# Relative-position bias table: set up in the first phase through a small DRAM buffer, with per-head DRAM expansion during the GDN phase

A Trainium2 kernel in Tile, reviewed for correctness before it was run.

## The reference

~~~python
import math
import jax, jax.numpy as jnp
from jax import lax
import numpy as np
D_MODEL = 2048
BATCH = 1
SEQ = 512
DEPTH = 1
DEC_BATCH = 1
DEC_SEQ = 64
PAST_LEN = 1024
CHUNK = 64
GDN_HEADS = 16
GDN_DK = 128
GDN_DV = 128
GDN_WIDTH = GDN_HEADS * GDN_DV
CONV_W = 4
CONV_CH = 2 * GDN_HEADS * GDN_DK + GDN_WIDTH
ATT_HEADS = 16
KV_HEADS = 2
HEAD_DIM = 128
ATT_WIDTH = ATT_HEADS * HEAD_DIM
IDX_HEADS = 16
IDX_DIM = 64
TOPK_MAX = 256
Q_BLOCK = 128
REL_BUCKETS = 32
REL_MAX_DIST = 128
EPS = 1e-6
IN_SIZES = (CONV_CH, GDN_WIDTH, GDN_HEADS, GDN_HEADS,
            ATT_WIDTH, KV_HEADS * HEAD_DIM, KV_HEADS * HEAD_DIM, ATT_WIDTH,
            IDX_HEADS * IDX_DIM, IDX_DIM, IDX_HEADS,
            D_MODEL, D_MODEL)
IN_DIM = sum(IN_SIZES)
kernel_name = 'hybrid_gdn_dsa_stream_step'
def rmsnorm(x, w):
    xf = x.astype(jnp.float32)
    y = xf * lax.rsqrt(jnp.mean(xf * xf, axis=-1, keepdims=True) + EPS)
    return (y * w.astype(jnp.float32)).astype(x.dtype)
def l2norm(x):
    return x * lax.rsqrt(jnp.sum(x * x, axis=-1, keepdims=True) + EPS)
def causal_conv(x, prev, w):
    xp = jnp.concatenate([prev.astype(x.dtype), x], axis=1)
    T = x.shape[1]
    y = xp[:, 0:T] * w[0]
    for j in range(1, CONV_W):
        y = y + xp[:, j:j + T] * w[j]
    return y, xp[:, -(CONV_W - 1):]
def rel_bucket(rel):
    nb = REL_BUCKETS // 2
    max_exact = nb // 2
    n = jnp.abs(rel)
    nf = jnp.maximum(n, 1).astype(jnp.float32)
    large = max_exact + (jnp.log(nf / max_exact) / math.log(REL_MAX_DIST / max_exact)
                         * (nb - max_exact)).astype(jnp.int32)
    large = jnp.minimum(large, nb - 1)
    return jnp.where(rel > 0, nb, 0) + jnp.where(n < max_exact, n, large)
def gated_delta_rule(q, k, v, g, beta, S0):
    B, T, H, DK = q.shape
    C = min(CHUNK, T)
    N = T // C
    def chunks(a):
        a = a.reshape((B, N, C, H) + a.shape[3:])
        return jnp.moveaxis(a, (1, 3), (0, 2))
    q, k, v, g, beta = chunks(q), chunks(k), chunks(v), chunks(g), chunks(beta)
    gc = jnp.cumsum(g, axis=-1)
    idx = jnp.arange(C)
    tril = idx[:, None] >= idx[None, :]
    strict = idx[:, None] > idx[None, :]
    decay = jnp.exp(jnp.where(tril, gc[..., :, None] - gc[..., None, :], -jnp.inf))
    kb = k * beta[..., None]
    A = jnp.where(strict, jnp.einsum('nbhid,nbhjd->nbhij', kb, k) * decay, 0.0)
    eye = jnp.eye(C, dtype=jnp.float32)
    Tm = lax.linalg.triangular_solve(eye + A, jnp.broadcast_to(eye, A.shape),
                                     left_side=True, lower=True, unit_diagonal=True)
    u = jnp.einsum('nbhij,nbhjd->nbhid', Tm, v * beta[..., None])
    w = jnp.einsum('nbhij,nbhjd->nbhid', Tm, kb * jnp.exp(gc)[..., None])
    qk = jnp.einsum('nbhid,nbhjd->nbhij', q, k) * decay
    q_dec = q * jnp.exp(gc)[..., None]
    k_dec = k * jnp.exp(gc[..., -1:] - gc)[..., None]
    g_last = jnp.exp(gc[..., -1])
    def step(S, xs):
        u_i, w_i, qk_i, qd_i, kd_i, gl_i = xs
        v_new = u_i - jnp.einsum('bhcd,bhde->bhce', w_i, S)
        o_i = jnp.einsum('bhcd,bhde->bhce', qd_i, S) + jnp.einsum('bhij,bhje->bhie', qk_i, v_new)
        S = S * gl_i[..., None, None] + jnp.einsum('bhcd,bhce->bhde', kd_i, v_new)
        return S, o_i
    S, o = lax.scan(step, S0, (u, w, qk, q_dec, k_dec, g_last))
    o = jnp.moveaxis(o, (0, 2), (1, 3)).reshape(B, T, H, -1)
    return o, S
def sparse_attention(q, qi, wi, q_pos, K, V, KI, topk, rel_bias):
    B, Tq = q.shape[:2]
    L = K.shape[1]
    k_pos = jnp.arange(L)
    dots = jnp.einsum('bthd,bsd->bths', qi.astype(jnp.float32), KI.astype(jnp.float32))
    score = jnp.einsum('bth,bths->bts', wi.astype(jnp.float32), jax.nn.relu(dots))
    visible = (k_pos[None, :] // CHUNK) <= (q_pos[:, None] // CHUNK)
    score = jnp.where(visible[None], score, -jnp.inf)
    top_val, top_idx = lax.top_k(score, topk)
    valid = jnp.isfinite(top_val)
    Ks = jax.vmap(lambda kb, ib: kb[ib])(K, top_idx)
    Vs = jax.vmap(lambda vb, ib: vb[ib])(V, top_idx)
    G = ATT_HEADS // KV_HEADS
    qg = q.reshape(B, Tq, KV_HEADS, G, HEAD_DIM)
    logits = jnp.einsum('btngd,btsnd->btngs', qg, Ks).astype(jnp.float32) * (HEAD_DIM ** -0.5)
    rel = top_idx - q_pos[None, :, None]
    bias = rel_bias[rel_bucket(rel)].astype(jnp.float32)
    bias = jnp.moveaxis(bias.reshape(B, Tq, topk, KV_HEADS, G), 2, 4)
    logits = jnp.where(valid[:, :, None, None, :], logits + bias, -jnp.inf)
    p = jax.nn.softmax(logits, axis=-1).astype(V.dtype)
    o = jnp.einsum('btngs,btsnd->btngd', p, Vs)
    return o.reshape(B, Tq, ATT_WIDTH)
def trunk_layer(x, c, conv_prev, S0, past, norm_w, w_ada, b_ada, w_in, w_conv, a_log, dt_bias,
                gdn_norm_w, w_branch_a, w_branch_b, w_out, rel_bias):
    B, T, _ = x.shape
    shift, scale, gate = jnp.split(jax.nn.silu(c) @ w_ada + b_ada, 3, axis=-1)
    h = rmsnorm(x, norm_w) * (1.0 + scale[:, None]) + shift[:, None]
    proj = h @ w_in
    (qkv_a, z_a, b_a, a_a, q_b, k_b, v_b, z_b, q_i, k_i, w_i, gl_a, gl_b) = jnp.split(
        proj, np.cumsum(IN_SIZES)[:-1].tolist(), axis=-1)
    conv_out, conv_new = causal_conv(qkv_a, conv_prev, w_conv)
    conv_out = jax.nn.silu(conv_out).astype(jnp.float32)
    qa, ka, va = jnp.split(conv_out, [GDN_HEADS * GDN_DK, 2 * GDN_HEADS * GDN_DK], axis=-1)
    qa = l2norm(qa.reshape(B, T, GDN_HEADS, GDN_DK)) * (GDN_DK ** -0.5)
    ka = l2norm(ka.reshape(B, T, GDN_HEADS, GDN_DK))
    va = va.reshape(B, T, GDN_HEADS, GDN_DV)
    beta = jax.nn.sigmoid(b_a.astype(jnp.float32))
    g = -jnp.exp(a_log.astype(jnp.float32)) * jax.nn.softplus(a_a.astype(jnp.float32) + dt_bias.astype(jnp.float32))
    o_a, S_new = gated_delta_rule(qa, ka, va, g, beta, S0.astype(jnp.float32))
    o_a = rmsnorm(o_a, gdn_norm_w) * jax.nn.silu(z_a.astype(jnp.float32)).reshape(B, T, GDN_HEADS, GDN_DV)
    y_a = o_a.reshape(B, T, GDN_WIDTH).astype(x.dtype) @ w_branch_a
    q_b = q_b.reshape(B, T, ATT_HEADS, HEAD_DIM)
    k_b = k_b.reshape(B, T, KV_HEADS, HEAD_DIM)
    v_b = v_b.reshape(B, T, KV_HEADS, HEAD_DIM)
    q_i = q_i.reshape(B, T, IDX_HEADS, IDX_DIM)
    w_i = w_i * ((IDX_HEADS ** -0.5) * (IDX_DIM ** -0.5))
    if past is None:
        K, V, KI = k_b, v_b, k_i
        topk = min(TOPK_MAX, K.shape[1] // 4)
        qb = min(Q_BLOCK, T)
        nblk = T // qb
        def blk(a):
            return jnp.moveaxis(a.reshape((B, nblk, qb) + a.shape[2:]), 1, 0)
        pos = jnp.arange(T).reshape(nblk, qb)
        o_b = lax.map(lambda xs: sparse_attention(xs[0], xs[1], xs[2], xs[3], K, V, KI, topk, rel_bias),
                      (blk(q_b), blk(q_i), blk(w_i), pos))
        o_b = jnp.moveaxis(o_b, 0, 1).reshape(B, T, ATT_WIDTH)
    else:
        k_past, v_past, ki_past = past
        P = k_past.shape[1]
        K = jnp.concatenate([k_past.astype(k_b.dtype), k_b], axis=1)
        V = jnp.concatenate([v_past.astype(v_b.dtype), v_b], axis=1)
        KI = jnp.concatenate([ki_past.astype(k_i.dtype), k_i], axis=1)
        topk = min(TOPK_MAX, K.shape[1] // 4)
        o_b = sparse_attention(q_b, q_i, w_i, P + jnp.arange(T), K, V, KI, topk, rel_bias)
    y_b = (o_b * jax.nn.silu(z_b)) @ w_branch_b
    merged = jax.nn.sigmoid(gl_a) * y_a + jax.nn.sigmoid(gl_b) * y_b
    x = x + gate[:, None] * (merged @ w_out)
    return x, (k_b, v_b, k_i, S_new, conv_new)
def setup_inputs(seed: int = 0) -> dict:
    key = jax.random.key(seed)
    ks = jax.random.split(key, 24)
    f32 = jnp.float32
    def nrm(k, shape, s):
        return jax.random.normal(k, shape, f32) * s
    dt = jnp.exp(jax.random.uniform(ks[15], (DEPTH, GDN_HEADS), f32, math.log(1e-3), math.log(1e-1)))
    return {
        'x_prompt': nrm(ks[0], (BATCH, SEQ, D_MODEL), 1.0),
        'x_sample': nrm(ks[1], (DEC_BATCH, DEC_SEQ, D_MODEL), 1.0),
        'c_prompt': nrm(ks[2], (BATCH, D_MODEL), 1.0),
        'c_sample': nrm(ks[3], (DEC_BATCH, D_MODEL), 1.0),
        'cache_k': nrm(ks[4], (DEPTH, DEC_BATCH, PAST_LEN, KV_HEADS, HEAD_DIM), 1.0),
        'cache_v': nrm(ks[5], (DEPTH, DEC_BATCH, PAST_LEN, KV_HEADS, HEAD_DIM), 1.0),
        'cache_idx_k': nrm(ks[6], (DEPTH, DEC_BATCH, PAST_LEN, IDX_DIM), 1.0),
        'state_gdn': nrm(ks[7], (DEPTH, DEC_BATCH, GDN_HEADS, GDN_DK, GDN_DV), 0.1),
        'state_conv': nrm(ks[8], (DEPTH, DEC_BATCH, CONV_W - 1, CONV_CH), 1.0),
        'norm_w': 1.0 + nrm(ks[9], (DEPTH, D_MODEL), 0.02),
        'w_ada': nrm(ks[10], (DEPTH, D_MODEL, 3 * D_MODEL), 0.5 * D_MODEL ** -0.5),
        'b_ada': nrm(ks[11], (DEPTH, 3 * D_MODEL), 0.02),
        'w_in': nrm(ks[12], (DEPTH, D_MODEL, IN_DIM), D_MODEL ** -0.5),
        'w_conv': nrm(ks[13], (DEPTH, CONV_W, CONV_CH), CONV_W ** -0.5),
        'a_log': jnp.log(jax.random.uniform(ks[14], (DEPTH, GDN_HEADS), f32, 1.0, 16.0)),
        'dt_bias': dt + jnp.log(-jnp.expm1(-dt)),
        'gdn_norm_w': 1.0 + nrm(ks[16], (DEPTH, GDN_DV), 0.02),
        'w_branch_a': nrm(ks[17], (DEPTH, GDN_WIDTH, D_MODEL), GDN_WIDTH ** -0.5),
        'w_branch_b': nrm(ks[18], (DEPTH, ATT_WIDTH, D_MODEL), ATT_WIDTH ** -0.5),
        'w_out': nrm(ks[19], (DEPTH, D_MODEL, D_MODEL), D_MODEL ** -0.5),
        'rel_bias': nrm(ks[20], (REL_BUCKETS, ATT_HEADS), 0.5),
        'final_norm_w': 1.0 + nrm(ks[21], (D_MODEL,), 0.02),
    }
def reference(x_prompt, x_sample, c_prompt, c_sample, cache_k, cache_v, cache_idx_k, state_gdn, state_conv,
              norm_w, w_ada, b_ada, w_in, w_conv, a_log, dt_bias, gdn_norm_w, w_branch_a, w_branch_b,
              w_out, rel_bias, final_norm_w):
    xp, xs = x_prompt, x_sample
    new_p, new_s = [], []
    for l in range(DEPTH):
        lw = (norm_w[l], w_ada[l], b_ada[l], w_in[l], w_conv[l], a_log[l], dt_bias[l], gdn_norm_w[l],
              w_branch_a[l], w_branch_b[l], w_out[l], rel_bias)
        Bp = xp.shape[0]
        conv0 = jnp.zeros((Bp, CONV_W - 1, CONV_CH), xp.dtype)
        S0 = jnp.zeros((Bp, GDN_HEADS, GDN_DK, GDN_DV), jnp.float32)
        xp, sp = trunk_layer(xp, c_prompt, conv0, S0, None, *lw)
        xs, ss = trunk_layer(xs, c_sample, state_conv[l], state_gdn[l],
                             (cache_k[l], cache_v[l], cache_idx_k[l]), *lw)
        new_p.append(sp)
        new_s.append(ss)
    y_prompt = rmsnorm(xp, final_norm_w)
    y_sample = rmsnorm(xs, final_norm_w)
    new_k_prompt = jnp.stack([s[0] for s in new_p])
    new_v_prompt = jnp.stack([s[1] for s in new_p])
    new_idx_k_prompt = jnp.stack([s[2] for s in new_p])
    new_gdn_prompt = jnp.stack([s[3] for s in new_p])
    new_conv_prompt = jnp.stack([s[4] for s in new_p])
    new_k_sample = jnp.stack([s[0] for s in new_s])
    new_v_sample = jnp.stack([s[1] for s in new_s])
    new_idx_k_sample = jnp.stack([s[2] for s in new_s])
    new_gdn_sample = jnp.stack([s[3] for s in new_s])
    new_conv_sample = jnp.stack([s[4] for s in new_s])
    return (y_prompt, y_sample, new_k_prompt, new_v_prompt, new_idx_k_prompt, new_gdn_prompt, new_conv_prompt,
            new_k_sample, new_v_sample, new_idx_k_sample, new_gdn_sample, new_conv_sample)
_drawn_inputs = setup_inputs
def setup_inputs(seed=0):
    import zlib
    import numpy as np
    out = dict(_drawn_inputs(seed))
    spreads = {}
    factors = {'cache_k': 6.431,
     'cache_v': 5.317,
     'cache_idx_k': 6.13,
     'gdn_norm_w': 8.0,
     'rel_bias': 7.501,
     'final_norm_w': 2.764}
    for name, (base, spread) in spreads.items():
        noise = np.random.default_rng([zlib.crc32(name.encode()), seed]).standard_normal(out[name].shape)
        drawn = base * np.exp(spread * noise) if base else spread * noise
        out[name] = __import__('jax').numpy.asarray(drawn.astype(out[name].dtype))
    for name, factor in factors.items():
        out[name] = (out[name] * factor).astype(out[name].dtype)
    return out
~~~

## The kernel before

This version passed the check below.

Parts that the change does not touch are left out, as marked.

~~~python
import math
from contextlib import ExitStack
import concourse.bass as bass
import concourse.tile as tile
from concourse import mybir
F32 = mybir.dt.float32
F32R = mybir.dt.float32r
I32 = mybir.dt.int32
AF = mybir.ActivationFunctionType
ALU = mybir.AluOpType
AX = mybir.AxisListType
PSUM = bass.MemoryType.PSUM
DRAM = bass.MemoryType.DRAM
D = 2048
KO = 16
TP = 512
TS = 64
T = 576
TX = 579
TXP = 643
TC = 640
PAST = 1024
NS = 1088
H = 16
EPS = 1e-6
NEG = -1e30
MARK = -3e38
O_QA, O_ZA, O_BA, O_QB, O_KB, O_VB, O_ZB, O_QI, O_KI, O_GA, O_GB = (
# ... lines 29 to 46 left out
class Plan:
    LAT = {"pe": 300, "dve": 350, "act": 350, "pool": 300}
# ... lines 49 to 93 left out
    def account_pe(self, out, ins, cost):
# ... lines 95 to 99 left out
        self.ready[out.name], self.by[out.name] = self.pe + self.LAT["pe"], "pe"
    def spawn(self, gen):
        t = Task(gen)
        t.due = self.pe
# ... lines 104 to 136 left out
    def bank(self, pool, key, n, name, count=1):
# ... lines 138 to 143 left out
        t = [pool.tile([128, 512], F32, tag=key, name=f"{name}_{x}") for x in range(count)]
# ... lines 145 to 156 left out
    def use(self, key, task):
        self.users.setdefault(key, []).append(task)
        return task
    def wait(self, *ts):
        while not all(t.done for t in ts):
            yield 200
class Kern(Plan):
# ... lines 164 to 188 left out
    def rsqrt(self, pool, x, shape, tag):
        V = self.V
        v = pool.tile(shape, I32, tag=tag + "v", name=tag + "v")
        t = pool.tile(shape, F32, tag=tag + "t", name=tag + "t")
# ... lines 193 to 207 left out
    def load(self, n):
# ... lines 209 to 212 left out
        raw = d["raw"] = self.wp.tile([128, 2048], F32, tag="wraw", name=f"wraw{n}")
# ... lines 214 to 218 left out
    def split(self, n, q, of=4, eng=None):
# ... lines 220 to 222 left out
        if q == 0:
            d["hi"] = self.wp.tile([128, 2048], F32R, tag="whi", name=f"whi{n}")
            d["lo"] = self.wp.tile([128, 2048], F32R, tag="wlo", name=f"wlo{n}")
# ... lines 226 to 252 left out
    def run_tile(self, n):
# ... lines 254 to 264 left out
        for part in range(2):
            for s in range(2):
                if not part:
                    ps[s] = self.pm.tile([128, 512], F32, tag="mm", name=f"mm{n}_{s}")
# ... lines 269 to 271 left out
    def run_last(self, n):
        hook = lambda i: self.split(n + 1, (i - 4) // 8) if i in (4, 12, 20, 28) else None
        for s in range(2):
            for t in (n, n + 1):
                ps = self.pm.tile([128, 512], F32, tag="mm", name=f"mm{t}_{s}")
# ... lines 277 to 279 left out
    def consts(self, ctx):
        nc, tc, i = self.nc, self.tc, self.i
        cp = self.cp = ctx.enter_context(tc.tile_pool(name="cp", bufs=1))
        self.ident = cp.tile([128, 128], F32, name="ident")
        self.A.dma_start(self.ident, i["k_ident"])
        self.mE = cp.tile([128, 2, 128], F32, name="mE")
        self.ones = cp.tile([128, 1], F32, name="ones")
        self.V.memset(self.ones, 1.0)
        self.pm = ctx.enter_context(tc.tile_pool(name="pm", bufs=3, space=PSUM))
        self.px = ctx.enter_context(tc.tile_pool(name="px", bufs=2, space=PSUM))
        self.pc = ctx.enter_context(tc.tile_pool(name="pc", bufs=2, space=PSUM))
        self.po = ctx.enter_context(tc.tile_pool(name="po", bufs=1, space=PSUM))
        self.dp = ctx.enter_context(tc.tile_pool(name="dp", bufs=1, space=DRAM))
        dt = self.dp.tile
        self.d_g = dt([16, TX], F32, name="d_g")
        self.d_kT = dt([2, 128, T], F32, name="d_kT")
        self.d_v = dt([T, 256], F32, name="d_v")
        self.d_oa = dt([H, 128, T], F32, name="d_oa")
        self.d_za = dt([H, 128, T], F32, name="d_za")
        self.d_gb = dt([H, 128, T], F32, name="d_gb")
        self.d_t = dt([2, KO, 128, T], F32, name="d_t")
        self.d_ya = dt([KO, 128, T], F32, name="d_ya")
        self.d_F = dt([16, 128, 384], F32, name="d_F")
        self.d_D = [dt([128, T], F32, name=f"d_D{e}") for e in range(2)]
    def tr(self, name):
        return self.bank(self.px, "tr", 2, name)
    def tp(self, name):
        return self.bank(self.pc, "pc", 2, name)
    def now(self, gen):
        try:
            while True:
                c = next(gen)
                self.pe += c
        except StopIteration as e:
            return e.value
    def rows_load(self, pool, parts, name, q):
        n = sum(p.shape[0] for p in parts)
        r = pool.tile([n, 128], F32, name="rows" + name, bufs=1)
# ... lines 318 to 330 left out
    def small_vectors(self, pool, rows):
        cp, V, A = self.cp, self.V, self.A
        ra, w0, w1, s0, s1 = rows
        v = cp.tile([128, 65], F32, name="veca")
# ... lines 335 to 337 left out
        self.cw = cp.tile([128, 4, 48], F32, name="cw")
# ... lines 339 to 341 left out
        self.cst = cp.tile([128, 3, 48], F32, name="cst")
# ... lines 343 to 345 left out
        self.newc = cp.tile([128, 6, 48], F32, name="newc")
    def c_vectors(self, pool, cr):
        V, A = self.V, self.A
        ct = pool.tile([128, T], F32, tag="ht", name="ctanh", bufs=3)[:32, :128]
# ... lines 350 to 354 left out
        self.cs = self.cp.tile([128, KO, 2], F32, name="cs")
        V.tensor_copy(self.cs, ps[:, :32].rearrange("p (s k) -> p k s", s=2))
        cz = pool.tile([128, KO, 32], F32, name="cz", bufs=1)
        V.memset(cz, 0.0)
        V.tensor_copy(cz[:, :, 0:2], self.cs)
        sel = pool.tile([96, 2], F32, name="sel", bufs=1)
# ... lines 361 to 363 left out
    def start(self, ctx, hctx):
        nc, tc, i, A, V, G, S = self.nc, self.tc, self.i, self.A, self.V, self.G, self.S
        hp = hctx.enter_context(tc.tile_pool(name="hp", bufs=1))
        hh = hp.tile([128, KO, T], F32R, name="hh")
        hl = hp.tile([128, KO, T], F32R, name="hl")
        self.h = (hh, hl)
        self.wp = ctx.enter_context(tc.tile_pool(name="wp", bufs=2, side="right"))
        r = lambda a: a.rearrange("o (n p) -> (o n) p", p=128)
        with tc.tile_pool(name="x0", bufs=2, side="right", reuse_waits="tile") as xp:
# ... lines 373 to 375 left out
            def load(m):
                if 2 * m < len(order):
                    g, w, c = order[2 * m]
                    col = 2048 * w + 512 * g
                    raws[m] = xp.tile([128, 2, 512], F32, tag="ada", name=f"wa{m}", bufs=8)
# ... lines 381 to 385 left out
            for t in range(5):
                xs.append(xp.tile([128, D if t < 4 else D // 2], F32, name=f"x{t}", bufs=1))
# ... lines 388 to 403 left out
            ss = xp.tile([128, 6], F32, name="ss", bufs=1)
            V.memset(ss, 1.0)
            s16 = xp.tile([128, 5, 8], F32, name="s16", bufs=1)
            fill, acc, mod = [], {}, {}
            def square(t, q):
                scr = xp.tile([128, T], F32, tag="ht", name=f"sq{t}{q}", bufs=3)
# ... lines 410 to 427 left out
            def fin(g, w):
                row = xp.tile([96, T], F32, tag="ht", name=f"row{g}{w}", bufs=3)
                V.tensor_copy(row[:, :512], acc[g, w][:96, :])
                def f():
# ... lines 432 to 434 left out
                    m = mod[g, w] = xp.tile([128, 4, 2], F32, tag=f"mod{w}", name=f"mod{g}{w}")
                    b = self.bada[:, 16 * w + 4 * g:16 * w + 4 * g + 4]
                    V.tensor_tensor(m, ps[:, 0:8].rearrange("p (a b) -> p a b", b=2),
                                    b.unsqueeze(2).to_broadcast([128, 4, 2]), op=ALU.add)
                    if w:
                        V.scalar_tensor_tensor(m, m, 1.0, self.nw[:, 4 * g:4 * g + 4].unsqueeze(2).to_broadcast([128, 4, 2]),
                                               op0=ALU.add, op1=ALU.mult)
                return f
            def feature(g, j):
                def f():
# ... lines 445 to 452 left out
                    def f1():
                        h = xp.tile([128, T], F32, tag="ht", name=f"h{k}", bufs=3)
# ... lines 455 to 470 left out
            pss = [self.pm.tile([128, 512], F32, tag="mm", name=f"mmp{x}") for x in range(3)]
            pss.append(self.po.tile([128, 512], F32, tag="po", name="mmp3"))
# ... lines 473 to 544 left out
    def misc_epi(self, ps, s):
        sl = slice(288 * s, 288 * s + 288)
        if s == 0:
            self.mT = self.p1.tile([128, T], F32, name="mT", bufs=1)
        self.A.activation(self.mT[:112, sl], ps[:112, :288], AF.Copy)
        if s == 1:
            self.misc_task = self.spawn(self.misc())
    def misc(self):
        i, o, p, A, V, G, mT = self.i, self.o, self.p1, self.A, self.V, self.G, self.mT
        cp = self.cp
        yield [mT]
        for a, b, at in ((0, TP, 0), (TP, T, TP + PAST)):
# ... lines 557 to 561 left out
        mt = p.tile([128, 5, 112], F32, name="mt", bufs=1)
# ... lines 563 to 570 left out
        dtb = p.tile([128, 2, 16], F32, name="dtb", bufs=1)
        self.S.dma_start(dtb[:, 0, :], i["dt_bias"].partition_broadcast(128).rearrange("p a b -> p (a b)"))
        self.S.dma_start(dtb[:, 1, :], i["a_log"].partition_broadcast(128).rearrange("p a b -> p (a b)"))
        yield [mt]
        self.S.dma_start(o["new_idx_k_prompt"].rearrange("l b (t p) c -> p (l b t) c", p=128), mt[:, 0:4, 0:64])
# ... lines 576 to 585 left out
        ea = p.tile([128, 16], F32, name="ea", bufs=1)
        A.activation(ea, dtb[:, 1, :], AF.Exp)
        x = p.tile(sh, F32, name="sx", bufs=1)
        V.tensor_tensor(x, mt[:, :, 96:112], dtb[:, 0, :].unsqueeze(1).to_broadcast(sh), op=ALU.add)
        e = p.tile(sh, F32, name="se", bufs=1)
        nx = p.tile(sh, F32, name="snx", bufs=1)
# ... lines 592 to 596 left out
        u = p.tile(sh, F32, name="su", bufs=1)
        V.tensor_scalar(u, e, 1.0, None, op0=ALU.add)
        ln = p.tile(sh, F32, name="sln", bufs=1)
        yield [u]
        A.activation(ln, u, AF.Ln)
        z = p.tile(sh, F32, name="sz", bufs=1)
# ... lines 603 to 611 left out
        g = p.tile(sh, F32, name="g", bufs=1)
        V.scalar_tensor_tensor(g, x, -1.0, ea.unsqueeze(1).to_broadcast(sh), op0=ALU.mult, op1=ALU.mult)
        G.memset(g[64:128, 4, :], 0.0)
        yield [g]
        gc = self.gc
        gl = p.tile(sh, F32, name="gl", bufs=1)
# ... lines 618 to 623 left out
        gr = p.tile([16, TX], F32, name="gr", bufs=1)
# ... lines 625 to 638 left out
    def cache_idx(self):
        i, p = self.i, self.p1
        c = p.tile([128, 8, 2, 64], F32, name="cik", bufs=1)
        src = i["cache_idx_k"].rearrange("l b (t p) c -> p (l b t) c", p=128)
# ... lines 643 to 652 left out
    def kv_epi(self, which, n):
        def epi(ps, s):
            if s == 0:
                self.room("kvT", 2)
                self.kvT[which, n] = self.p1.tile([128, T], F32, tag="kvT", name=f"kvT{which}{n}")
            kT = self.kvT[which, n]
            self.A.activation(kT[:, 288 * s:288 * s + 288], ps[:, :288], AF.Copy)
            if s == 1:
                self.use("kvT", self.spawn(self.kv(which, n, kT, list(self.users.get("kvT", [])))))
        return epi
    def kv(self, which, n, kT, before):
        o, p, V = self.o, self.p1, self.V
        yield from self.wait(*before)
        if n == 0:
            self.tok[which] = p.tile([128, 5, 256], F32, tag="kvtok", name="tok" + which, bufs=1)
# ... lines 668 to 685 left out
    def qi_epi(self, m):
        def epi(ps, s):
            A, V, p = self.A, self.V, self.p1
            if s == 0:
                self.room("qi", 2)
                self.qi = p.tile([128, 2, TP], F32R, tag="qi", name=f"qi{m}")
# ... lines 692 to 697 left out
            if s:
                qs = self.qss[m % 2]
                for R in halves:
                    self.two(ps[R, 224:288], qs[R, 0, R], qs[R, 1, R])
                self.score_tasks.append(self.use("qi", self.spawn(self.score(m, q, qs))))
        return epi
    def score(self, m, qi, qs):
        p, A = self.p1, self.A
        accs, acs = self.msk, self.msks
        if m:
            yield from self.wait(self.score_tasks[m - 1])
        else:
            yield from self.wait(self.misc_task, self.cache_task)
        units = []
        for s in range(2):
# ... lines 713 to 723 left out
        for n, (parts, w, acc, sc, first) in enumerate(units):
# ... lines 725 to 729 left out
            r = p.tile([128, 512], F32, tag="relu", name=f"relu{m}_{n}")
# ... lines 731 to 736 left out
        if m == 7:
            yield from self.topk_all()
            self.topk_task = self.spawn(self.topks())
    def topk_all(self):
        A, V = self.A, self.V
        accs, acs = self.msk, self.msks
        up = self.p1.tile([64, NS], F32, name="accup", bufs=1)
# ... lines 744 to 751 left out
    def topk(self, a, k, name):
        V = self.V
        for r in range(k // 8):
            m = self.ap.tile([128, 8], F32, tag="max8", name=f"max8{name}{r}", bufs=2)
# ... lines 756 to 771 left out
    def conv_epi(self, j, h):
        m = 16 * j + h
        def epi(ps, s):
            A, V, G, p = self.A, self.V, self.G, self.p2
            if s == 0:
                self.room("raw", 2)
                raw = self.craw = p.tile([128, 582], F32, tag="raw", name=f"raw{m}")
# ... lines 779 to 781 left out
            else:
                raw = self.craw
                A.activation(raw[:, 291:515], ps[:, :224], AF.Copy)
                V.tensor_copy(raw[:, 518:582], ps[:, 224:288])
                t = self.use("raw", self.spawn(self.conv(j, h, raw)))
                if j == 2:
                    self.heads[h]["vtask"] = t
        return epi
    def conv(self, j, h, raw):
# ... lines 791 to 797 left out
        y = p.tile([128, TX], F32, tag="cv", name=f"cv{m}", bufs=1)
# ... lines 799 to 806 left out
        th = p.tile([128, TX], F32, tag="th", name=f"th{m}", bufs=1)
# ... lines 808 to 811 left out
        else:
            if h > 1:
                yield from self.wait(self.heads[h - 2]["scan"])
            full = st["qk"[j]] = p.tile([128, TXP], F32, tag="qk"[j], name="qk"[j] + str(h))
            G.memset(full[:, TX:], 0.0)
# ... lines 817 to 820 left out
        if j < 2:
            yield from self.wait(st["dec"])
            st["front" + "qk"[j]] = self.spawn((self.front_q, self.front_k)[j](st))
        if j == 2:
            yield from self.vtok(st)
    def tokens(self, st, nm, src, s):
        h, A = st["h"], self.A
        dst = st[nm] = self.p2.tile([128, 5, 128], F32, tag=nm, name=f"{nm}{h}")
# ... lines 829 to 842 left out
    def decays(self, st):
        A, V, G, p, h = self.A, self.V, self.G, self.p2, st["h"]
        if h > 1:
            yield from self.wait(self.heads[h - 2]["scan"])
        gB = st["gB"] = p.tile([128, TX], F32, tag="gB", name=f"gB{h}")
        self.S.dma_start(gB, self.d_g[h:h + 1, :].partition_broadcast(128).rearrange("p a b -> p (a b)"))
        sh = [128, 4, 128]
        yield from self.take("dd")
        d = p.tile([128, T], F32, tag="dd", name=f"dd{h}", bufs=1)
        G.memset(d[64:128, TP:], 0.0)
        yield [gB]
        V.tensor_tensor(by_chunk(d), by_chunk(gB), self.gc[:, 0:4, h].unsqueeze(2).to_broadcast(sh), op=ALU.subtract)
        V.tensor_scalar(d[:64, TP:], gB[:64, 515:TX], self.gc[:64, 4, h:h + 1], None, op0=ALU.subtract)
        e1x = p.tile([128, TC], F32, tag="e1", name=f"e1{h}")
        G.memset(e1x[:, T:], 0.0)
        e1 = e1x[:, :T]
        e2 = p.tile([128, T], F32, tag="e2", name=f"e2{h}")
        for e, m, op in ((e1, 0, ALU.min), (e2, 1, ALU.max)):
            V.scalar_tensor_tensor(by_chunk(e), by_chunk(d), 0.0, self.mE[:, m, :].unsqueeze(1).to_broadcast(sh), op0=op, op1=ALU.add)
            V.scalar_tensor_tensor(e[:, TP:], d[:, TP:], 0.0, self.mE[:, m, 0:64], op0=op, op1=ALU.add)
        self.drop("dd")
# ... lines 864 to 868 left out
    def within(self, name, k, x, dst):
        V = self.V
# ... lines 871 to 878 left out
    def front_k(self, st):
# ... lines 880 to 883 left out
        dg = p.tile([128, T], F32, tag="dd", name=f"dg{h}", bufs=1)
        ss = p.tile([128, 5], F32, tag="ssk", name=f"ssk{h}")
        G.memset(ss[64:128, 4:5], 1.0)
        d4 = dg[:, 0:256].rearrange("p (a b) -> p a b", b=64)
        for s in range(2):
            R = slice(64 * s, 64 * s + 64)
            V.tensor_tensor(d4[R], kk[R, :, R], self.diag[R].unsqueeze(1).to_broadcast([64, 4, 64]), op=ALU.mult)
        V.tensor_tensor(dg[:64, 256:320], ks, self.diag[:64, :], op=ALU.mult)
        V.tensor_reduce(ss[:, 0:4], d4, axis=AX.X, op=ALU.add)
# ... lines 893 to 896 left out
        sc = p.tile([128, 3, 5], F32, tag="sc", name=f"sc{h}", bufs=3)
        brk, sA, wr = sc[:, 0, :], sc[:, 1, :], sc[:, 2, :]
        V.tensor_tensor(brk, self.beta[:, :, h], rk, op=ALU.mult)
        V.scalar_tensor_tensor(sA, brk, -1.0, rk, op0=ALU.mult, op1=ALU.mult)
        V.tensor_tensor(by_chunk(N), by_chunk(N), sA[:, 0:4].unsqueeze(2).to_broadcast([128, 4, 128]), op=ALU.mult)
        V.tensor_scalar(N[:64, TP:], N[:64, TP:], sA[:64, 4:5], None, op0=ALU.mult)
        V.tensor_tensor(wr, sA, self.egc[:, :, h], op=ALU.mult)
        st.update(wr=wr, brk=brk)
        st["solve"] = self.spawn(self.solve(st))
    def front_q(self, st):
        A, V, G, p, h, K, Q, QK = self.A, self.V, self.G, self.p2, st["h"], st["k"], st["q"], st["QK"]
        yield from self.take("th")
        yield [Q], 1500.0
        sq = p.tile([128, TX], F32, tag="th", name=f"sq{h}", bufs=1)
# ... lines 911 to 918 left out
        ss = p.tile([128, 5], F32, tag="ssq", name=f"ssq{h}")
# ... lines 920 to 924 left out
        gl = st["gl"] = p.tile([128, 5], F32, tag="egl", name=f"egl{h}")
# ... lines 926 to 931 left out
    def solve(self, st):
        A, V, G, S, p, h, N = self.A, self.V, self.G, self.S, self.p2, st["h"], st["N"]
        if h > 1:
            yield from self.wait(self.heads[h - 2]["scan"])
        TTX = p.tile([128, TC], F32, tag="TT", name=f"TT{h}")
        TT = TTX[:, :T]
        G.memset(TTX[:64, T:], 0.0)
        G.memset(TTX[64:128, TP:], 0.0)
        T1 = p.tile([128, 288], F32, tag="T1", name=f"T1{h}")
# ... lines 941 to 944 left out
        dN = self.dp.tile([128, T], F32, tag="dN", name=f"dN{h}", bufs=2)
        S.dma_start(dN, N)
        yield [dN]
        MX = p.tile([128, 16, 16], F32, tag="M", name=f"M{h}", bufs=1)
        M, X = MX[0:36], MX[64:100]
# ... lines 950 to 952 left out
        tmp = p.tile([36, 64], F32, tag="Mt", name=f"Mt{h}", bufs=1)
        for j in range(1, 15):
            n = 15 - j
            w = [36, n, j]
            tv = tmp[:, :n * j].rearrange("p (a b) -> p a b", b=j)
            V.tensor_tensor(tv, M[:, j + 1:16, j:j + 1].to_broadcast(w), M[:, j:j + 1, 0:j].to_broadcast(w), op=ALU.mult)
            V.tensor_tensor(M[:, j + 1:16, 0:j], M[:, j + 1:16, 0:j], tv, op=ALU.add)
            yield ("dve", self.solve_gap)
# ... lines 961 to 967 left out
        Df = p.tile([128, T], F32, tag="Df", name=f"Df{h}", bufs=1)
# ... lines 969 to 971 left out
        B = [slice(32 * b, 32 * b + 32) for b in range(4)]
        blk = [(t, g) for t in range(5) for g in range(4 if t < 4 else 2)]
        yield [TT, Df], 3000.0
        Z = p.tile([128, 5, 32], F32, tag="Z", name=f"Z{h}", bufs=1)
# ... lines 976 to 979 left out
        V.tensor_tensor(Z[:, 0:4, :], pz[:, 0:128].rearrange("p (a b) -> p a b", b=32),
                        self.ur.unsqueeze(1).to_broadcast([128, 4, 32]), op=ALU.mult)
        V.tensor_tensor(Z[0:64, 4, :], pz[0:64, 128:160], self.ur[0:64], op=ALU.mult)
        yield [Z], 300.0
# ... lines 984 to 998 left out
        for step in range(2):
# ... lines 1000 to 1009 left out
            for s in range(2):
                R = slice(64 * s, 64 * s + 32)
# ... lines 1012 to 1017 left out
        Y = p.tile([64, 256], F32, tag="Mt", name=f"Y{h}", bufs=1)
# ... lines 1019 to 1033 left out
    def scan(self, st):
# ... lines 1035 to 1040 left out
        S0 = p.tile([128, 128], F32, tag="S0", name=f"S0{h}", bufs=1)
        S_.dma_start(S0, i["state_gdn"][0, 0, h])
        yield [TT, kd, vb]
        ot = p.tile([128, 5, 128], F32, tag="ot", name=f"ot{h}", bufs=1)
        S = None
        for c in (0, 1, 4, 2, 3):
            n, a, b = chunk(c)
            Sc = S0 if c == 4 else S
            po = self.po.tile([128, 512], F32, tag="po", name=f"po{h}{c}")
            if Sc is not None:
# ... lines 1051 to 1053 left out
                r = p.tile([128, 128], F32, tag="r", name=f"r{h}{c}", bufs=1)
# ... lines 1055 to 1060 left out
            x = p.tile([128, 128], F32, tag="x", name=f"x{h}{c}")
# ... lines 1062 to 1066 left out
            Sn = p.tile([128, 128], F32, tag="S", name=f"S{h}{c}", bufs=3)
# ... lines 1068 to 1075 left out
            else:
                S = Sn
        S_.dma_start(o["new_gdn_prompt"][0, 0, h], S)
        self.drop("po")
        os = p.tile([128, 5], F32, tag="os", name=f"os{h}")
        oT = p.tile([128, T], F32, tag="oT", name=f"oT{h}", bufs=1)
# ... lines 1082 to 1086 left out
        fs = p.tile([128, 2, 5], F32, tag="fs", name=f"fs{h}")
# ... lines 1088 to 1105 left out
        A.activation(oT[:, TP:], pt[:, :64], AF.Copy, scale=self.gnw)
        yield [oT]
        S_.dma_start(self.d_oa[h], oT)
        self.drop("scan")
    def head_pre(self, h):
        def pre():
            if h == 0:
                self.join(self.misc_task)
            if h >= 3:
                self.join(self.heads[h - 3]["scan"])
            st = self.heads[h] = dict(h=h)
            st["dec"] = self.spawn(self.decays(st))
            st["scan"] = self.spawn(self.scan(st))
        return pre
    def q_pre(self, h):
        def pre():
            if h >= 2:
                self.join(self.heads[h - 2]["scan"])
        return pre
    def bias_setup(self):
        i, p, V, S = self.i, self.p3, self.V, self.S
        oh = p.tile([32, 512], F32, tag="L3", name="oh", bufs=1)
        S.dma_start(oh, i["k_onehot"])
        rb = p.tile([32, 16], F32, name="rb", bufs=1)
        S.dma_start(rb, i["rel_bias"])
        self.far = p.tile([128, 16], F32, name="far", bufs=1)
        S.dma_start(self.far, i["rel_bias"][15:16, :].partition_broadcast(128).rearrange("p a b -> p (a b)"))
        yield [oh, rb, self.far], 9000
        ps = yield from self.tr("biasp")
        self.mm(ps[:16, :], rb, oh)
        f = p.tile([16, 512], F32, tag="PT3", name="bf", bufs=1)
        V.tensor_copy(f, ps[:16, :])
        self.fars = p.tile([128, 8], F32, name="fars", bufs=1)
        v = self.far.rearrange("p (a b) -> p a b", b=2)
        for s in range(2):
            V.tensor_copy(self.fars[64 * s:64 * s + 64, :], v[64 * s:64 * s + 64, :, s])
        yield [f]
        S.dma_start(self.d_F, f[:, 0:384].unsqueeze(1).to_broadcast([16, 128, 384]))
        yield [self.d_F]
    def toeplitz(self, h, n, w):
        a = self.d_F[h]
        return bass.AP(tensor=a.tensor, offset=a.offset + 127, ap=[[383, n], [1, w]])
    def conv_out(self):
        o, p = self.o, self.p3
        f = self.newc.rearrange("p a b -> p (a b)")
        for g, name in enumerate(("prompt", "sample")):
            dst = o["new_conv_" + name].rearrange("l b j (m p) -> (l b j m) p", p=128)
            for a, n in ((0, 96), (96, 48)):
                pt = yield from self.tr(f"nc{g}{a}")
                self.T32(pt[:n, :128], f[:, 144 * g + a:144 * g + a + n])
                r = p.tile([128, 128], F32, tag="ncr", name=f"ncr{g}{a}")
# ... lines 1157 to 1159 left out
    def kv_load(self, n):
        i, p, S = self.i, self.p3, self.S
        KT = p.tile([128, T], F32, tag="KT", name=f"KT{n}", bufs=1)
        S.dma_start(KT, self.d_kT[n])
        V = p.tile([128, 13, 128], F32, tag="V", name=f"V{n}", bufs=1)
# ... lines 1165 to 1167 left out
        KC = p.tile([128, PAST], F32, tag="KC", name=f"KC{n}", bufs=1)
        self.kvs = (KT, KC, V)
        for g in range(2):
            k = p.tile([128, 4, 128], F32, tag="kst", name=f"kst{n}{g}", bufs=1)
            S.dma_start(k, i["cache_k"][0, 0, 512 * g:512 * g + 512, n, :].rearrange("(t p) c -> p t c", p=128))
            yield [k]
            pt = yield from self.tr(f"kcp{n}{g}")
            for t in range(4):
                self.T32(pt[:, 128 * t:128 * t + 128], k[:, t, :])
            self.V.tensor_copy(KC[:, 512 * g:512 * g + 512], pt)
            yield None
        yield [V, KT, KC]
    def attend(self, a):
        S, p, h = self.S, self.p3, a["h"]
        yield from self.wait(self.kv_task, self.bias_task)
        BT = p.tile([128, 256], F32, tag="BT", name=f"BT{h}")
        S.dma_start(BT, self.toeplitz(h, 128, 256))
        yield [BT, a["qT"], a["zt"]]
        yield from self.wait(*[self.spawn(self.attend_block(a, t, BT)) for t in (3, 2, 1, 0)])
        if h % 2:
            a["sample"] = self.spawn(self.attend_sample(h // 2))
    def attend_block(self, a, t, BT):
        V, A, p, h = self.V, self.A, self.p3, a["h"]
        KT, KC, VV = self.kvs
        sc = 128 ** -0.5
# ... lines 1193 to 1199 left out
        L = p.tile([128, nk], F32, tag=f"L{t}", name=f"L{h}{t}", bufs=1)
        if n0:
            A.activation(L[:, :n0], pl[:, :n0], AF.Identity, bias=self.far[:, h:h + 1], scale=sc)
        V.scalar_tensor_tensor(L[:, n0:nk], pl[:, n0:nk], sc, BT[:, 256 - w:], op0=ALU.mult, op1=ALU.add)
        yield [L]
# ... lines 1205 to 1208 left out
        PT = p.tile([128, nk], F32, tag=f"PT{t}", name=f"PT{h}{t}", bufs=1)
# ... lines 1210 to 1216 left out
    def softmax(self, L, mask, name, tag):
        V, A, p = self.V, self.A, self.p3
        s = p.tile([128, 4], F32, tag="sm" + tag, name="sm" + name, bufs=2)
        V.tensor_tensor_reduce(out=L, in0=L, in1=mask, scale=1.0, scalar=MARK, op0=ALU.add, op1=ALU.max, accum_out=s[:, 0:1])
# ... lines 1221 to 1227 left out
    def attend_sample(self, m):
        V, A, S, p = self.V, self.A, self.S, self.p3
        KT, KC, VV = self.kvs
        sc = 128 ** -0.5
        at = [self.att[2 * m], self.att[2 * m + 1]]
        qs = at[0]["qs"]
        BT = p.tile([128, 192], F32, tag="BTs", name=f"BTs{m}")
# ... lines 1235 to 1238 left out
        L = p.tile([128, NS], F32, tag="Ls", name=f"Ls{m}", bufs=1)
        for g, (k, n, n0) in enumerate(((KC[:, 0:512], 512, 512), (KC[:, 512:1024], 512, 384), (KT[:, TP:T], 64, 0))):
# ... lines 1241 to 1243 left out
            if n0:
                A.activation(L[:, a:a + n0], pl[:, :n0], AF.Identity, bias=self.fars[:, m:m + 1], scale=sc)
            if n0 < n:
                b = a + n0 - 896
# ... lines 1248 to 1251 left out
        po = self.po.tile([128, 512], F32, tag="po", name=f"obs{m}")
        for g in range(3):
# ... lines 1254 to 1261 left out
            PT = p.tile([128, 512], F32, tag="PTs", name=f"PTs{m}{g}", bufs=2)
# ... lines 1263 to 1275 left out
    def qb_pre(self, h):
        def pre():
            if h % 8 == 0:
                if h:
                    self.join(self.att[h - 1]["task"])
                    self.join(self.att[h - 1]["sample"])
                self.kv_task = self.spawn(self.kv_load(h // 8))
            if h >= 2:
                self.join(self.att[h - 2]["task"])
# ... lines 1285 to 1288 left out
    def qb_epi(self, h):
        def epi(ps, s):
            A, V, p = self.A, self.V, self.p3
            if s == 0:
                a = self.att[h] = dict(h=h)
                a["qT"] = p.tile([128, TP], F32, tag="qT", name=f"qT{h}")
                if h % 2 == 0:
                    a["qs"] = p.tile([128, 128], F32, tag="qs", name=f"qs{h}")
# ... lines 1297 to 1306 left out
    def zb_epi(self, h):
        def epi(ps, s):
            p, a = self.p3, self.att[h]
            if s == 0:
                a["zt"] = p.tile([128, T], F32, tag="zt", name=f"zt{h}", bufs=4)
            self.silu2(ps, s, a["zt"])
            if s == 1:
# ... lines 1314 to 1317 left out
                a["gb"] = p.tile([128, T], F32, tag="gb", name=f"gb{h}", bufs=3)
                a["task"] = self.spawn(self.attend(a))
        return epi
    def gate_epi(self, b, j):
        def epi(ps, s):
            if s == 0:
# ... lines 1324 to 1326 left out
                self.gth = p.tile([128, T], F32, tag="gth", name=f"gth{b}{j}", bufs=n)
            th = self.gth
            self.A.activation(th[:, 288 * s:288 * s + 288], ps[:, :288], AF.Tanh, scale=0.5)
            if s == 1:
                self.use(self.gpool(), self.spawn(self.store(self.d_t[b, j], th)))
        return epi
    def store(self, dst, src):
        yield [src]
        self.S.dma_start(dst, src)
    def gate_vectors(self):
        V, p, i = self.V, self.p3, self.i
        raws = {}
        def load(n):
            if n < 64:
                raws[n] = p.tile([128, 512], F32, tag="gada", name=f"gada{n}", bufs=2)
# ... lines 1342 to 1344 left out
        for n in range(64):
            g, k = n // 16, n % 16
            load(n + 1)
            if k == 0:
                acc = [p.tile([128, 512], F32, tag=f"gacc{s}", name=f"gacc{s}{g}", bufs=1) for s in range(2)]
# ... lines 1350 to 1358 left out
            if k == 15:
# ... lines 1360 to 1364 left out
                r = p.tile([128, 4, 2], F32, tag="gr", name=f"gr{g}")
                b = self.bada[:, 32 + 4 * g:36 + 4 * g]
                V.tensor_tensor(r, ps[:, 0:8].rearrange("p (a b) -> p a b", b=2), b.unsqueeze(2).to_broadcast([128, 4, 2]), op=ALU.add)
                V.tensor_scalar(self.gate[:, 4 * g:4 * g + 4, :], r, 0.5, None, op0=ALU.mult)
    def za_epi(self, h):
        def epi(ps, s):
            p = self.gpool()
            if s == 0:
                n = 2 if p is self.p2 else 1
                self.room(p, n)
                self.gth = p.tile([128, T], F32, tag="gth", name=f"gz{h}", bufs=n)
            self.silu2(ps, s, self.gth)
            if s == 1:
                self.use(p, self.spawn(self.store(self.d_za[h], self.gth)))
        return epi
    def load_ga(self):
        units = [(h, s) for h in range(H) for s in range(2)]
        t = {}
        def load(n):
            if n < len(units):
                h, s = units[n]
                t[n] = [self.p5.tile([128, 288], F32, tag=g, name=f"{g}{n}", bufs=3) for g in ("oa", "za")]
# ... lines 1387 to 1398 left out
    def ya_pre(self, j):
        def pre():
            self.room("br", 2)
            self.ta = self.p6.tile([128, T], F32, tag="oa", name=f"ta{j}")
            self.S.dma_start(self.ta, self.d_t[0, j])
        return pre
    def ya_epi(self, j):
        def epi(ps, s):
# ... lines 1407 to 1409 left out
            if s == 1:
                self.use("br", self.spawn(self.store(self.d_ya[j], t)))
        return epi
    def load_gb(self):
        for h in range(H):
            t = self.p6.tile([128, T], F32, tag="gbl", name=f"gbl{h}")
# ... lines 1416 to 1419 left out
    def yb_pre(self, j):
        def pre():
# ... lines 1422 to 1425 left out
            self.tb = self.p6.tile([128, T], F32, tag="oa", name=f"tb{j}")
            self.S.dma_start(self.tb, self.d_t[1, j])
            self.yl = self.p6.tile([128, T], F32, tag="gbl", name=f"yl{j}")
            self.S.dma_start(self.yl, self.d_ya[j])
        return pre
    def yb_epi(self, j):
        def epi(ps, s):
# ... lines 1433 to 1436 left out
            if s == 1:
                self.use("br", self.spawn(self.merge(j, t)))
        return epi
    def merge(self, j, t):
# ... lines 1441 to 1447 left out
    def wo_epi(self, j):
        def epi(ps, s):
            A, p = self.A, self.p8
            if s == 0:
                self.room("og", 2)
                g = self.og[j] = p.tile([128, T], F32, tag="og", name=f"og{j}")
                A.activation(g[:, :288], ps[:, :288], AF.Copy, scale=self.gate[:, j, 0:1])
                if j >= KO - 2:
                    self.cols[j] = self.spawn(self.out_cols(j, g, (0, 1)))
            else:
                g = self.og[j]
                A.activation(g[:, 288:TP], ps[:, :224], AF.Copy, scale=self.gate[:, j, 0:1])
                A.activation(g[:, TP:], ps[:, 224:288], AF.Copy, scale=self.gate[:, j, 1:2])
                self.use("og", self.spawn(self.out_cols(j, g, (2, 3, 4) if j >= KO - 2 else range(5))))
            if j == KO - 1 and s == 0:
                self.spawn(self.finish((0, 1), self.cols[KO - 2], self.cols[KO - 1]))
        return epi
    def out_cols(self, j, g, ts):
# ... lines 1466 to 1479 left out
        for t in ts:
            n = 128 if t < 4 else 64
            scr = p.tile([128, 128], F32, tag="fscr", name=f"fscr{j}{t}")
            A.activation(scr[:n], x[:n, t, c], AF.Square, accum_out=self.sq[:n, t, j:j + 1])
        if j < KO - 1:
            yield 1500
            V.tensor_tensor(x[:, a:b, c], x[:, a:b, c], self.fw[:, c].unsqueeze(1).to_broadcast([128, b - a, 128]), op=ALU.mult)
            if 4 in ts:
                V.tensor_tensor(x[:64, 4, c], x[:64, 4, c], self.fw[:64, c], op=ALU.mult)
    def finish(self, ts, *after):
        V, A, p, o, x = self.V, self.A, self.p8, self.o, self.x
        yield from self.wait(*after)
        a, b, w = ts[0], ts[-1] + 1, len(ts)
        ss = p.tile([128, 5], F32, tag="ssf", name=f"ssf{a}")[:, :w]
# ... lines 1494 to 1556 left out
    def pool(self, name, side="right", bufs=2):
        c = ExitStack()
        return c, c.enter_context(self.tc.tile_pool(name=name, bufs=bufs, side=side, reuse_waits="tile"))
# ... lines 1560 to 1562 left out
    def open_gdn(self):
# ... lines 1564 to 1567 left out
        zero = self.p2.tile([128, T], F32, tag="Df", name="zero", bufs=1)
        self.G.memset(zero, 0.0)
        for d in self.d_D:
            self.S.dma_start(d, zero)
        self.slack = 0.0
        self.gpool = lambda: self.p2
    def open_att(self):
        self.drain()
        self.c2.close()
        self.c3, self.p3 = self.pool("p3")
        self.slack = 0.0
        self.gpool = lambda: self.p3
        self.bias_task = self.spawn(self.bias_setup())
        self.spawn(self.conv_out())
        self.spawn(self.gate_vectors())
        self.qb_pre(0)()
    def open_ga(self):
        self.drain()
        self.c3.close()
        self.catt.close()
        self.cga, p = self.pool("gp", bufs=1)
        self.ga = [p.tile([128, KO, T], F32R, name=f"ga{s}") for s in range(2)]
        self.c5, self.p5 = self.pool("p5", side="left")
        self.gpool = lambda: self.p5
        self.spawn(self.load_ga())
    def open_branch(self):
        self.drain()
# ... lines 1595 to 1598 left out
        self.gb = [p.tile([128, KO, T], F32R, name=f"gb{s}") for s in range(2)]
        self.gb_task = self.spawn(self.load_gb())
        self.ya_pre(0)()
    def close_ga(self):
        self.cga.close()
        self.cmg, p = self.pool("mp", bufs=1)
        self.mg = [p.tile([128, KO, T], F32R, name=f"mg{s}") for s in range(2)]
    def open_final(self):
# ... lines 1607 to 1612 left out
        self.x = p.tile([128, 5, D], F32, name="xf", bufs=1)
        S.dma_start(self.x[:, 0:4, :], i["x_prompt"][0].rearrange("(t p) d -> p t d", p=128))
        S.dma_start(self.x[:64, 4, :], i["x_sample"][0])
        self.fw = p.tile([128, D], F32, name="fw", bufs=1)
        S.dma_start(self.fw, i["final_norm_w"].partition_broadcast(128))
        self.sq = p.tile([128, 5, KO], F32, name="sqf", bufs=1)
        self.V.memset(self.sq[64:128, 4, :], 1.0)
    def run(self):
        tc = self.tc
        with ExitStack() as ctx:
            ctx.enter_context(tc.manual_schedule())
            self.consts(ctx)
            cp = self.cp
            self.wi = cp.tile([128, 4, 16], F32, name="wi")
            self.wis = cp.tile([128, 8], F32, name="wis")
            for n in ("beta", "gc", "egc", "kds"):
                setattr(self, n, cp.tile([128, 5, 16], F32, name=n))
            self.gate = cp.tile([128, KO, 2], F32, name="gate")
            self.diag = cp.tile([128, 64], F32, name="diag")
            self.ur = cp.tile([128, 32], F32, name="ur")
            self.heads, self.att, self.kvT, self.tok = {}, {}, {}, {}
            self.score_tasks, self.topk_task = [], None
            self.topk_gap, self.solve_gap, self.gada_gap = 100, 0, 5000
            self.plan()
            self.hctx = ExitStack()
            pss = self.start(ctx, self.hctx)
            self.catt, self.ap = self.pool("att", bufs=1)
            self.msk = [self.ap.tile([128, 128 * t + 128], F32, name=f"msk{t}") for t in range(4)]
            self.msks = self.ap.tile([128, NS], F32, name="msks")
            self.c1, self.p1 = self.pool("p1")
            self.gpool, self.p2 = lambda: self.p1, None
            p = self.p1
            self.kih, self.kil = (p.tile([128, TP + NS], F32R, name=n, bufs=1) for n in ("kih", "kil"))
            self.kiz = p.tile([128, 2, TP], F32R, name="kiz", bufs=1)
            for x, R in enumerate((slice(64, 128), slice(0, 64))):
                self.V.tensor_scalar(self.kiz[R, x, :].rearrange("p (a b) -> p a b", b=128),
                                     self.ident[R].unsqueeze(1).to_broadcast([64, 4, 128]), 0.0, None, op0=ALU.mult)
            self.qss = []
            for b in range(2):
                q = p.tile([128, 2, 128], F32R, name=f"qss{b}", bufs=1)
                self.V.tensor_scalar(q, self.ident.unsqueeze(1).to_broadcast([128, 2, 128]), 0.0, None, op0=ALU.mult)
                self.qss.append(q)
            self.tri = p.tile([128, 2, 128], F32, name="tri", bufs=1)
            self.cache_task = self.spawn(self.cache_idx())
            self.load(3)
            for n in range(2):
                for s in range(2):
                    self.stream[n]["epi"](pss[2 * n + s], s)
            self.S.dma_start(self.tri, self.i["k_tri"])
            self.load(4)
            for n in range(2, len(self.stream) - 2):
                self.run_tile(n)
            self.run_last(n + 1)
            self.drain()
# ... lines 1667 to 1693 left out
_INS = ["x_prompt", "x_sample", "c_prompt", "c_sample", "cache_k", "cache_v", "cache_idx_k", "state_gdn",
        "state_conv", "norm_w", "w_ada", "b_ada", "w_in", "w_conv", "a_log", "dt_bias", "gdn_norm_w",
        "w_branch_a", "w_branch_b", "w_out", "rel_bias", "final_norm_w"]
_OUTS = [("y_prompt", (1, 512, 2048)), ("y_sample", (1, 64, 2048)),
         ("new_k_prompt", (1, 1, 512, 2, 128)), ("new_v_prompt", (1, 1, 512, 2, 128)),
# ... lines 1699 to 1703 left out
def kernel(**inputs):
# ... lines 1705 to 1711 left out
    for n, a in data.items():
        arrays["in_" + n] = a
        ins[n] = nc.dram_tensor("in_" + n, a.shape, mybir.dt.from_np(a.dtype), kind="ExternalInput").ap()
    for n, shape in _OUTS:
        outs[n] = nc.dram_tensor("out_" + n, shape, F32, kind="ExternalOutput").ap()
# ... lines 1717 to 1721 left out
~~~

## The change

The attention bias rows used to be computed and replicated 128 times in one DMA when the attention phase opened, so the first attention heads waited on it. The setup now runs as a task in the first phase. It stores only the [16, 384] rows in DRAM as `d_f` and keeps `far` and `fars` in the constant pool. Each GDN head then expands one row into `d_F[h]` with a DRAM-to-DRAM broadcast on the GpSimd queue. By the time attention begins the whole Toeplitz source is in place, and `attend` waits only for the K/V load.

~~~diff
--- before.py
+++ after.py
@@ -298,8 +298,9 @@
         self.d_za = dt([H, 128, T], F32, name="d_za")
         self.d_gb = dt([H, 128, T], F32, name="d_gb")
         self.d_t = dt([2, KO, 128, T], F32, name="d_t")
         self.d_ya = dt([KO, 128, T], F32, name="d_ya")
+        self.d_f = dt([16, 384], F32, name="d_f")
         self.d_F = dt([16, 128, 384], F32, name="d_F")
         self.d_D = [dt([128, T], F32, name=f"d_D{e}") for e in range(2)]
     def tr(self, name):
         return self.bank(self.px, "tr", 2, name)
@@ -1112,8 +1113,9 @@
             if h == 0:
                 self.join(self.misc_task)
             if h >= 3:
                 self.join(self.heads[h - 3]["scan"])
+            self.bias_rows(h)
             st = self.heads[h] = dict(h=h)
             st["dec"] = self.spawn(self.decays(st))
             st["scan"] = self.spawn(self.scan(st))
         return pre
@@ -1122,27 +1124,28 @@
             if h >= 2:
                 self.join(self.heads[h - 2]["scan"])
         return pre
     def bias_setup(self):
-        i, p, V, S = self.i, self.p3, self.V, self.S
-        oh = p.tile([32, 512], F32, tag="L3", name="oh", bufs=1)
+        i, p, cp, V, S = self.i, self.p1, self.cp, self.V, self.S
+        oh = p.tile([32, 512], F32, name="oh", bufs=1)
         S.dma_start(oh, i["k_onehot"])
         rb = p.tile([32, 16], F32, name="rb", bufs=1)
         S.dma_start(rb, i["rel_bias"])
-        self.far = p.tile([128, 16], F32, name="far", bufs=1)
-        S.dma_start(self.far, i["rel_bias"][15:16, :].partition_broadcast(128).rearrange("p a b -> p (a b)"))
-        yield [oh, rb, self.far], 9000
+        far = self.far
+        S.dma_start(far, i["rel_bias"][15:16, :].partition_broadcast(128).rearrange("p a b -> p (a b)"))
+        yield [oh, rb, far], 3000
         ps = yield from self.tr("biasp")
         self.mm(ps[:16, :], rb, oh)
-        f = p.tile([16, 512], F32, tag="PT3", name="bf", bufs=1)
+        f = p.tile([16, 512], F32, name="bf", bufs=1)
         V.tensor_copy(f, ps[:16, :])
-        self.fars = p.tile([128, 8], F32, name="fars", bufs=1)
-        v = self.far.rearrange("p (a b) -> p a b", b=2)
+        v = far.rearrange("p (a b) -> p a b", b=2)
         for s in range(2):
             V.tensor_copy(self.fars[64 * s:64 * s + 64, :], v[64 * s:64 * s + 64, :, s])
         yield [f]
-        S.dma_start(self.d_F, f[:, 0:384].unsqueeze(1).to_broadcast([16, 128, 384]))
-        yield [self.d_F]
+        S.dma_start(self.d_f, f[:, 0:384])
+        yield [self.d_f]
+    def bias_rows(self, h):
+        self.G.dma_start(self.d_F[h], self.d_f[h:h + 1].unsqueeze(1).to_broadcast([1, 128, 384]))
     def toeplitz(self, h, n, w):
         a = self.d_F[h]
         return bass.AP(tensor=a.tensor, offset=a.offset + 127, ap=[[383, n], [1, w]])
     def conv_out(self):
@@ -1178,9 +1181,9 @@
             yield None
         yield [V, KT, KC]
     def attend(self, a):
         S, p, h = self.S, self.p3, a["h"]
-        yield from self.wait(self.kv_task, self.bias_task)
+        yield from self.wait(self.kv_task)
         BT = p.tile([128, 256], F32, tag="BT", name=f"BT{h}")
         S.dma_start(BT, self.toeplitz(h, 128, 256))
         yield [BT, a["qT"], a["zt"]]
         yield from self.wait(*[self.spawn(self.attend_block(a, t, BT)) for t in (3, 2, 1, 0)])
@@ -1576,9 +1579,8 @@
         self.c2.close()
         self.c3, self.p3 = self.pool("p3")
         self.slack = 0.0
         self.gpool = lambda: self.p3
-        self.bias_task = self.spawn(self.bias_setup())
         self.spawn(self.conv_out())
         self.spawn(self.gate_vectors())
         self.qb_pre(0)()
     def open_ga(self):
@@ -1628,8 +1630,10 @@
             for n in ("beta", "gc", "egc", "kds"):
                 setattr(self, n, cp.tile([128, 5, 16], F32, name=n))
             self.gate = cp.tile([128, KO, 2], F32, name="gate")
             self.diag = cp.tile([128, 64], F32, name="diag")
+            self.far = cp.tile([128, 16], F32, name="far")
+            self.fars = cp.tile([128, 8], F32, name="fars")
             self.ur = cp.tile([128, 32], F32, name="ur")
             self.heads, self.att, self.kvT, self.tok = {}, {}, {}, {}
             self.score_tasks, self.topk_task = [], None
             self.topk_gap, self.solve_gap, self.gada_gap = 100, 0, 5000
@@ -1652,8 +1656,9 @@
                 q = p.tile([128, 2, 128], F32R, name=f"qss{b}", bufs=1)
                 self.V.tensor_scalar(q, self.ident.unsqueeze(1).to_broadcast([128, 2, 128]), 0.0, None, op0=ALU.mult)
                 self.qss.append(q)
             self.tri = p.tile([128, 2, 128], F32, name="tri", bufs=1)
+            self.bias_task = self.spawn(self.bias_setup())
             self.cache_task = self.spawn(self.cache_idx())
             self.load(3)
             for n in range(2):
                 for s in range(2):
~~~

## The check

The check is the build for the chip, then a run in the instruction-level simulator with its race detector on. The run must end, and the outputs must be finite and agree with the reference within bounds. The ways it can end:

A. it passes
B. a data race: two accesses to the same memory (SBUF, PSUM or DRAM) that nothing orders, a PSUM bank conflict among them
C. a semaphore race: a wait that different increments can meet, or an increment or clear that is not ordered with a wait and can change what the wait sees
D. deadlock or hang: instructions wait on each other for ever, whether the build finds the cycle, the simulator stops, or the run times out
E. NaN or inf turns up in an output or on the way
F. wrong values: finite, but they differ from the reference by more than the check allows
G. a read of memory that was never written or still holds another tile's data, or an access out of bounds
H. the build refuses the kernel: no space, an operand or instruction that the hardware rules do not allow, or a check of the builder such as low-precision accumulation
I. the chip stops the program with an error

## The review, before the run

**Order of `d_f` and `d_F`.** `S.dma_start(self.d_f, f[:, 0:384])` is emitted by `bias_setup`, spawned before the first epilogues of phase 1. `bias_rows(0)` reads `d_f` from `head_pre(0)`, which joins `misc_task` but not `bias_task`. If the read were traced first, it would hit unwritten DRAM.

The bias task is short: three loads, a 3000 slack, one matmul, three copies and a store. Its `oh`, `rb` and `bf` live in `p1`, which is closed before the GDN heads use `p2`. The misc, K/V and eight `qi` tiles also come first, so the store is traced well before head 0. Once traced, Tile orders the SP write before the Pool read.

**`d_F` against the Toeplitz read.** The read starts at `a.offset + 127` with `[[383, n], [1, w]]`. Its last element is 127 + 127·383 + 255 = 49023, inside the 128·384 = 49152 elements of `d_F[h]`. Every element of that slab is written once by head h's own DMA. The GDN heads precede `open_att`, which drains, so all sixteen writes are traced before any `attend`. The hand-built AP keeps `a.tensor`, as in the version that passed, so Tile still sees the dependence. Dropping `bias_task` from `attend` removes only a planner wait.

**Values.** Before, `d_F[h, r, :]` was `f[h, 0:384]`. It still is, with no arithmetic change. `far` and `fars` are written once in phase 1 and read in phase 3 from `cp`, which is never closed early. The `fars` copies use the same partition slices.

**PSUM.** `biasp` takes a `tr` bank. The matmul and its evacuating copy follow with no yield between, so the slot cannot be held by an untraced reader. Pools `pm`, `px`, `pc` and `po` use 3+2+2+1 = 8 banks, unchanged.

**Deadlock.** Each new instruction depends only on instructions traced earlier. `oh`, `rb` and `bf` have `bufs=1` and separate names, so no slot wait arises. The Pool DMA waits on a store finished long before.

**SBUF space.** Phase 1 gains 2048 + 64 + 2048 bytes per partition. Visible `p1` tiles come to about 66.5 KB, with `hp` 73,728, `wp` 49,152, `att` about 9.5 KB and `cp` about 6.6 KB. The total is near 206 KB decimal against about 208 KiB usable (the Trainium skill, "SBUF — State Buffer": 224 KiB less 16 KiB of DMA scratch), so it fits.

The constant pool grows 96 bytes in every phase. Phase 2 is tight: about 73.1 KB of `p2` tiles in roughly 73.9 KB left, a margin of several hundred bytes, though omitted lines blur it. The start phase leaves about 1.3 KB.

**DMA legality.** DRAM to DRAM on the GpSimd queue, same dtype and a repeated source is allowed, and each destination element is named once. It is 128 runs of 1536 bytes, far from any descriptor limit.

**Least trusted line.** `self.G.dma_start(self.d_F[h], self.d_f[h:h + 1].unsqueeze(1).to_broadcast([1, 128, 384]))`. The integer index makes the destination [128, 384], while the source is [1, 128, 384]. Element counts and order agree, so the transfer is right if the builder compares counts or ignores unit dims. A strict shape test would refuse it at head 0. Elsewhere the kernel flattens such sources with `rearrange("p a b -> p (a b)")`, which fits a strict test or mere habit. The extra dim has size one and carries no data, so acceptance is more likely than refusal.

Chances: A 0.63, B 0.03, C 0.01, D 0.03, E 0.01, F 0.02, G 0.03, H 0.23, I 0.01.

Forecast: A

## The result

The version passed the check. It also gave the right result on a Trainium2 chip.

## Which parts matter

Each of these was run through the same check:

- the change without its part at lines 1131 to 1139 (from `self.far = p.tile([128, 16], F32, name="far", bufs=1)`) of the kernel before: deadlocked ("DeadlockException: Deadlock detected! / Tile mm15_1_3418 (needed by I-3419, InstMatmult from kernel.py::173) is waiting for a slot of tag 'mm' of pool 'pm' (bufs=3); all of that tag's slots are held by mm14_0_3223, mm14_1_3277, mm15_0_3369. / If the tiles on a line above must be live at the same time, raise bufs= for their tag or give some of them another tag.")

## Why

**`far` and `fars` outlive phase 1.** Both are filled in `bias_setup`, whose pool is now `self.p1`, and read in the attention phase by `bias=self.far[:, h:h + 1]` and `bias=self.fars[:, m:m + 1]`. The change allocates them with `self.far = cp.tile([128, 16], F32, name="far")` and its `fars` twin. The visible code opens `cp` on the outer `ctx`, so no phase change hands their bytes to another tile.

The run with lines 1131 to 1139 put back decides how much this matters. In that variant `p` is already `self.p1`, so `self.far = p.tile(...)` and `self.fars = p.tile(...)` replace the `cp` tiles with phase-1 tiles. The build then deadlocked over slots.

In code order the holders `mm14_0`, `mm14_1` and `mm15_0` come first, and the waiter `mm15_1` follows. The waiter needs one of the three `mm` slots, and those need the holders' readers to run.

The likely rest of the cycle is this. Later pools reuse the bytes of `p1`, so a holder's epilogue wants to write a tile that lies over `far` or `fars`. Those bytes are not free until the attention heads have read the biases. Those reads come later in the code than `mm15_1`, and their logits need further matmuls on the in-order tensor engine. The message names only the `mm` slots; the link through `far` is inferred.

The part put back also restores the 9000 slack and the `PT3` tag of `bf`. They were not separated from the two allocations. `PT3` now falls in `p1`, where no visible tile shares it, so it is an unlikely cause.

**`oh`, `rb` and `bf` may stay in `p1`.** Their last readers are the matmul and the store to `d_f`, all inside `bias_setup`. Nothing after phase 1 holds their bytes.

**`d_f` before `d_F`.** The store is `S.dma_start(self.d_f, f[:, 0:384])`; the read is in `bias_rows`. They are on different queues. Tile makes the read wait for the store, provided the store is traced first. `head_pre(0)` visibly joins only `misc_task`, and the change removes the one visible wait on `bias_task`. So the order rests on the task finishing early or on a drain that is not visible. Had the read been traced first, it would have met DRAM that was never written, which the simulator fills with NaN. The passing run shows the order is right in this schedule. It does not show which line guarantees it.

**`d_F` before the Toeplitz read.** `head_pre(h)` emits each expansion itself, not in a task, and the GDN heads are traced before `open_att` closes their pool, so every per-head expansion is traced by then. The DRAM handle in `toeplitz` is unchanged, so the dependence is still seen. Element (p, j) lies at 127 + 383p + j = 384p + (127 − p + j). For the 256-column read the column stays between 0 and 382, inside row p. Each such read therefore sees only head h's own row of `f`, as before.

**The broadcast shape.** The destination `self.d_F[h]` is [128, 384] and the source is [1, 128, 384]. The build accepted the pair and the outputs agree, so the element order is right. Whether the builder drops unit dims or compares counts is not settled.

**SBUF space.** `cp` grows by 96 bytes per partition, and `p1` by 2048 + 64 + 2048. The build placed everything. The remaining margin is not shown.

## On a chip

For this version little is left open: it also gave the right result on a Trainium2 chip, as the result states. The DRAM hand-offs rest on Tile's semaphore waits, because the Trainium skill ("DMA: Bandwidth & Descriptors") says that a DMA reading what an earlier one wrote is ordered only by the first one's completion semaphore. That page and "SBUF — State Buffer" also say that DMAs issued from GpSimd can be held up by some VectorE work, so the timing of the per-head expansions is open; no timing was shown.

## The review in hindsight

The forecast was right. The step that held the most weight was: "`far` and `fars` are written once in phase 1 and read in phase 3 from `cp`, which is never closed early." The run with those allocations put back in `p1` deadlocked, which fits that step.

The review filed it under values and gave it one sentence. Its deadlock paragraph considers only the new instructions and the `bufs=1` tiles, and never asks what a phase-1 tile with phase-3 readers would do to the slots. That is the place where the one variant that was run failed.

The largest doubt was 0.23 for a refusal by the build, with the shapes in `bias_rows` as the least trusted line; the build accepted them.

The argument for `d_f` before `d_F` rests on the task being "short", on `p1` closing before the GDN heads, and on the store being traced "well before head 0". The result agrees, but no visible line enforces it. The review noted the missing join and then closed the point by plausibility.

## What to carry to other kernels

When setup work moves to an earlier phase, list each tile it fills and find its last reader. A tile read after the phase's pool closes belongs in a pool that lives as long as the reader; here the variant that left two such tiles in the phase pool deadlocked, and the message named only PSUM slots, not those tiles. When such a message points at a matmul, look also for what the holders' readers may be waiting to write. For data passed through DRAM, check that the write is traced before the read, since Tile adds its wait in that order and a DMA queue by itself does not order the two.
